# Final norm of the second token half: late square sums and the order of the last transposes on the tensor engine

A Trainium2 kernel in raw Bass, reviewed for correctness before it was run.

## The reference

~~~python
import jax, jax.numpy as jnp
from jax import lax
import numpy as np
D_MODEL = 1024
BATCH = 1
SEQ = 1024
DEPTH = 1
MEM_LEN = 256
D_MIX = D_MODEL
SB_HEAD_DIM = 64
SB_WIDTH = D_MIX // 2
SB_HEADS = SB_WIDTH // SB_HEAD_DIM
POOL_WIDTH = D_MIX - SB_WIDTH
POOL_WINDOWS = (2, 4, 8, 16)
POOL_GROUPS = len(POOL_WINDOWS)
POOL_GROUP_DIM = POOL_WIDTH // POOL_GROUPS
IN_COLS = 3 * SB_WIDTH + POOL_WIDTH
Q_BLOCK = 128
MEM_HEADS = 4
MEM_HEAD_DIM = D_MODEL // MEM_HEADS
D_FF = 256 * ((8 * D_MODEL // 3 + 255) // 256)
FFN_RESIDUAL_WEIGHT = 0.5
EPS = 1e-6
kernel_name = "hybrid_stickbreaking_pool_macaron_layer"
def rmsnorm(x, g):
    xf = x.astype(jnp.float32)
    xf = xf * lax.rsqrt(jnp.mean(xf * xf, axis=-1, keepdims=True) + EPS)
    return xf.astype(x.dtype) * g
def swiglu(h, w_gate, w_up, w_down):
    return (jax.nn.silu(h @ w_gate) * (h @ w_up)) @ w_down
def stick_breaking_attention(q, k, v):
    S = q.shape[2]
    scale = q.shape[-1] ** -0.5
    outs = []
    for i in range(S // Q_BLOCK):
        q0 = i * Q_BLOCK
        kv_len = q0 + Q_BLOCK
        q_blk = q[:, :, q0:kv_len]
        k_pre = k[:, :, :kv_len]
        v_pre = v[:, :, :kv_len]
        z = jnp.einsum("bhqd,bhkd->bhqk", q_blk, k_pre).astype(jnp.float32) * scale
        q_pos = q0 + jnp.arange(Q_BLOCK)
        k_pos = jnp.arange(kv_len)
        strict = k_pos[None, :] < q_pos[:, None]
        log_rest = jnp.where(strict, jax.nn.log_sigmoid(-z), 0.0)
        suffix = lax.cumsum(log_rest, axis=3, reverse=True) - log_rest
        a = jnp.where(strict, jnp.exp(jax.nn.log_sigmoid(z) + suffix), 0.0)
        outs.append(jnp.einsum("bhqk,bhkd->bhqd", a.astype(v.dtype), v_pre))
    return jnp.concatenate(outs, axis=2)
def causal_multiscale_pool(u):
    B, S, _ = u.shape
    uf = u.astype(jnp.float32).reshape(B, S, POOL_GROUPS, POOL_GROUP_DIM)
    cs = jnp.concatenate([jnp.zeros_like(uf[:, :1]), jnp.cumsum(uf, axis=1)], axis=1)
    pos = jnp.arange(S)
    pooled = []
    for g, w in enumerate(POOL_WINDOWS):
        hi = cs[:, 1:, g]
        lo = cs[:, jnp.maximum(pos + 1 - w, 0), g]
        count = jnp.minimum(pos + 1, w).astype(jnp.float32)
        pooled.append((hi - lo) / count[None, :, None])
    pooled = jnp.stack(pooled, axis=2)
    return (pooled - uf).astype(u.dtype)
def memory_cross_attention(h, mem_n, w_q, w_kv, w_o):
    B, S, _ = h.shape
    M = mem_n.shape[1]
    q = (h @ w_q).reshape(B, S, MEM_HEADS, MEM_HEAD_DIM)
    kv = (mem_n @ w_kv).reshape(B, M, 2, MEM_HEADS, MEM_HEAD_DIM)
    k, v = kv[:, :, 0], kv[:, :, 1]
    s = jnp.einsum("bshd,bmhd->bhsm", q, k).astype(jnp.float32) * (MEM_HEAD_DIM ** -0.5)
    p = jax.nn.softmax(s, axis=-1).astype(v.dtype)
    o = jnp.einsum("bhsm,bmhd->bshd", p, v).reshape(B, S, D_MODEL)
    return o @ w_o
def parallel_head_group_mixer(h, w_in, w_pool, pool_scale, w_out):
    B, S, _ = h.shape
    proj = h @ w_in
    q, k, v, u = jnp.split(proj, [SB_WIDTH, 2 * SB_WIDTH, 3 * SB_WIDTH], axis=-1)
    to_heads = lambda t: t.reshape(B, S, SB_HEADS, SB_HEAD_DIM).transpose(0, 2, 1, 3)
    o_sb = stick_breaking_attention(to_heads(q), to_heads(k), to_heads(v))
    o_sb = o_sb.transpose(0, 2, 1, 3).reshape(B, S, SB_WIDTH)
    pooled = causal_multiscale_pool(u)
    o_pool = jnp.einsum("bsgc,gcd->bsgd", pooled, w_pool).reshape(B, S, POOL_WIDTH) * pool_scale
    return jnp.concatenate([o_sb, o_pool], axis=-1) @ w_out
def setup_inputs(seed: int = 0) -> dict:
    key = jax.random.key(seed)
    ks = jax.random.split(key, 24)
    def dense(k, shape, fan_in):
        return jax.random.normal(k, shape, jnp.float32) * fan_in ** -0.5
    def gain(k, shape):
        return 1.0 + 0.02 * jax.random.normal(k, shape, jnp.float32)
    L, D = DEPTH, D_MODEL
    return {
        "x": jax.random.normal(ks[0], (BATCH, SEQ, D), jnp.float32),
        "mem": jax.random.normal(ks[1], (BATCH, MEM_LEN, D), jnp.float32),
        "ffn1_norm": gain(ks[2], (L, D)),
        "ffn1_w_gate": dense(ks[3], (L, D, D_FF), D),
        "ffn1_w_up": dense(ks[4], (L, D, D_FF), D),
        "ffn1_w_down": dense(ks[5], (L, D_FF, D), D_FF),
        "mix_norm": gain(ks[6], (L, D)),
        "w_in": dense(ks[7], (L, D, IN_COLS), D),
        "w_pool": dense(ks[8], (L, POOL_GROUPS, POOL_GROUP_DIM, POOL_GROUP_DIM), POOL_GROUP_DIM),
        "pool_scale": gain(ks[9], (L, POOL_WIDTH)),
        "w_out": dense(ks[10], (L, D_MIX, D), D_MIX),
        "mem_q_norm": gain(ks[11], (L, D)),
        "mem_kv_norm": gain(ks[12], (L, D)),
        "mem_w_q": dense(ks[13], (L, D, D), D),
        "mem_w_kv": dense(ks[14], (L, D, 2 * D), D),
        "mem_w_o": dense(ks[15], (L, D, D), D),
        "ffn2_norm": gain(ks[16], (L, D)),
        "ffn2_w_gate": dense(ks[17], (L, D, D_FF), D),
        "ffn2_w_up": dense(ks[18], (L, D, D_FF), D),
        "ffn2_w_down": dense(ks[19], (L, D_FF, D), D_FF),
        "final_norm": gain(ks[20], (D,)),
    }
def reference(x, mem, ffn1_norm, ffn1_w_gate, ffn1_w_up, ffn1_w_down, mix_norm, w_in, w_pool,
              pool_scale, w_out, mem_q_norm, mem_kv_norm, mem_w_q, mem_w_kv, mem_w_o,
              ffn2_norm, ffn2_w_gate, ffn2_w_up, ffn2_w_down, final_norm):
    for l in range(DEPTH):
        x = x + FFN_RESIDUAL_WEIGHT * swiglu(rmsnorm(x, ffn1_norm[l]), ffn1_w_gate[l], ffn1_w_up[l], ffn1_w_down[l])
        x = x + parallel_head_group_mixer(rmsnorm(x, mix_norm[l]), w_in[l], w_pool[l], pool_scale[l], w_out[l])
        x = x + memory_cross_attention(rmsnorm(x, mem_q_norm[l]), rmsnorm(mem, mem_kv_norm[l]),
                                       mem_w_q[l], mem_w_kv[l], mem_w_o[l])
        x = x + FFN_RESIDUAL_WEIGHT * swiglu(rmsnorm(x, ffn2_norm[l]), ffn2_w_gate[l], ffn2_w_up[l], ffn2_w_down[l])
    return rmsnorm(x, final_norm)
_drawn_inputs = setup_inputs
def setup_inputs(seed=0):
    import zlib
    import numpy as np
    out = dict(_drawn_inputs(seed))
    spreads = {}
    factors = {'ffn1_norm': 6.43,
     'mix_norm': 4.202,
     'pool_scale': 5.936,
     'mem_q_norm': 8.0,
     'mem_kv_norm': 8.0,
     'ffn2_norm': 22.798,
     'final_norm': 8.691}
    for name, (base, spread) in spreads.items():
        noise = np.random.default_rng([zlib.crc32(name.encode()), seed]).standard_normal(out[name].shape)
        drawn = base * np.exp(spread * noise) if base else spread * noise
        out[name] = __import__('jax').numpy.asarray(drawn.astype(out[name].dtype))
    for name, factor in factors.items():
        out[name] = (out[name] * factor).astype(out[name].dtype)
    return out
~~~

## The kernel before

This version passed the check below.

Parts that the change does not touch are left out, as marked.

~~~python
from contextlib import ExitStack
import concourse.bass as bass
from concourse import mybir
ALU = mybir.AluOpType
ACT = mybir.ActivationFunctionType
F32 = mybir.dt.float32
F32R = mybir.dt.float32r
AX_X = mybir.AxisListType.X
P = 128
HALF = 512
EPS = 1e-6
POOL_WINDOWS = (2, 4, 8, 16)
PAD = max(POOL_WINDOWS)
def layer_program(nc, x, mem, ffn1_norm, ffn1_w_gate, ffn1_w_up, ffn1_w_down, mix_norm, w_in, w_pool,
                  pool_scale, w_out, mem_q_norm, mem_kv_norm, mem_w_q, mem_w_kv, mem_w_o,
                  ffn2_norm, ffn2_w_gate, ffn2_w_up, ffn2_w_down, final_norm, out):
    _, SEQ, D = x.shape
    MEM = mem.shape[1]
    F = ffn1_w_gate.shape[2]
    DC = D // P
    TC = SEQ // P
    HT = HALF // P
    FC = F // P
    PAIRS = FC // 2
    MC = MEM // P
    SBW = D // 2
    HEADS = SBW // 64
    SB_SCALE = 64 ** -0.5
    MHEADS = 4
    HD = D // MHEADS // P
    MEM_SCALE = (D // MHEADS) ** -0.5
    NG = len(POOL_WINDOWS)
    PAIR_ORDER = (0, 3, 1, 2)
    AT_BLOCKS = 24
    AT_FIRST = {0: 16, 3: 0, 1: 16, 2: 0}
    assert D == 1024 and SEQ == 2 * HALF and PAIRS == 11 and MC == 2
    ctx = ExitStack()
    with ctx:
        def sb(name, shape, dt=F32, into=ctx):
            return into.enter_context(nc.sbuf_tensor(name, shape, dt))
        def sem(name):
            return ctx.enter_context(nc.semaphore(name))
        ARENA = 220
# ... lines 44 to 60 left out
        QC = DC // 2
# ... lines 62 to 64 left out
        ORDER = (1, 6, 7, 2, 5, 4, 3)
# ... lines 66 to 86 left out
        t_tmp = [{k: at(40 + 2 * n, f"t_tmp_{k}", [P, HALF]) for n, k in enumerate(("T1", "T3", "T2", "T4"))},
                 {"T1": diag, "T3": made_in[0]["s65"], "T2": made_in[1]["s65"], "T4": made_in[1]["s6"]}]
        x_rows = at(140, "x_rows", [P, TC, D])
        sr_hi = at(32, "sr_hi", [P, 4, HALF], F32R)
        sr_lo = at(40, "sr_lo", [P, 4, HALF], F32R)
# ... lines 92 to 116 left out
        r2 = laid(172,
                    [("v_all", [P, TC, SBW], F32)],
                    [("memT_hi", [P, DC, MEM], F32R), ("memT_lo", [P, DC, MEM], F32R),
                     ("mem_rows", [P, MC, D], F32), ("mem_tmp", [P, 2, MEM], F32),
# ... lines 121 to 158 left out
        PLACES = len(pool_hi)
# ... lines 160 to 162 left out
        BETAS = 5
# ... lines 164 to 169 left out
        var = sb("var", [P, 8, HT])
        x_sq = sb("x_sq", [P, TC])
        std = sb("std", [P, 8, HT])
        rstd = sb("rstd", [P, 8, 4, HT])
        mstat = sb("mstat", [P, 2, 4, HT])
        mvar = sb("mvar", [P, 8, MC])
        fstat = sb("fstat", [P, 8, TC])
        q_spill_hi = nc.dram_tensor("q_spill_hi", [SBW, SEQ], F32).ap()
        q_spill_lo = nc.dram_tensor("q_spill_lo", [SBW, SEQ], F32).ap()
        k_spill_hi = nc.dram_tensor("k_spill_hi", [SBW, SEQ], F32).ap()
        k_spill_lo = nc.dram_tensor("k_spill_lo", [SBW, SEQ], F32).ap()
        h_spill = nc.dram_tensor("h_spill", [2, F, HALF], F32).ap()
        ps = ctx.enter_context(nc.psum_tensor("ps", [P, 8, HALF], F32))
        s_const, s_counts = sem("s_const"), sem("s_counts")
        s_rows_in = sem("s_rows_in")
        s_gains_ps, s_gains = sem("s_gains_ps"), sem("s_gains")
        s_x_in = [sem(f"s_x_in{t}") for t in range(TC)]
        s_row_sq = sem("s_row_sq")
        s_xt_ps = sem("s_xt_ps")
# ... lines 189 to 200 left out
        BLOCKS = ("A11", "B11", "A21", "A22", "B12", "B22", "A12", "B21")
        p2_in = {k: [sem(f"p2_in_{k}_{g}") for g in range(3)] for k in BLOCKS}
        p2_sum, p2_hi, p2_lo, p2_step, p2_add = (
            sem("p2_sum"), sem("p2_hi"), sem("p2_lo"), sem("p2_step"), sem("p2_add"))
        GATE_W, UP_W, DOWN_W = ((ffn1_w_gate[0], ffn2_w_gate[0]), (ffn1_w_up[0], ffn2_w_up[0]),
                                (ffn1_w_down[0], ffn2_w_down[0]))
        NM = 2 * PAIRS
        MATS = NM - 2
        def nth_product(r, m, p):
            return 7 * (MATS * r + m - 2) + ORDER.index(p) + 1
        SUMS = (5, 6, 7, 3)
# ... lines 212 to 221 left out
        QUARTERS = ("c11", "c21", "c12", "c22")
        HOME = {"c11": "c11", "c21": "s6", "c12": "s1", "c22": "s7"}
# ... lines 224 to 232 left out
        NTH = {0: 0, 2: 1, 3: 2, 4: 3, 5: 4, 6: 5}
        TMADE, TSPLIT = ("T1", "T3", "T2", "T4"), ("T2", "T1", "T3", "T4")
        C_SLOT = {(0, 0, 0): 1, (0, 0, 1): 6, (0, 1, 0): 7, (0, 1, 1): 2,
                  (1, 0, 0): 5, (1, 0, 1): 4, (1, 1, 0): 3, (1, 1, 1): 8}
        C_BANK = {(0, 0, 0): 0, (0, 0, 1): 2, (1, 0, 0): 1, (1, 0, 1): 3,
                  (0, 1, 0): 4, (0, 1, 1): 5, (1, 1, 0): 6, (1, 1, 1): 2}
        FIRST_ORDER = (((0, 0), (1, 0), (0, 1), (1, 1)), ((0, 0), (0, 1), (1, 0), (1, 1)))
# ... lines 240 to 243 left out
        STEPS = 7 * PAIRS
        PRODUCTS = (1, 5, 6, 3, 7, 2, 4)
        USES = {1: ("A11", "B11", "A21"), 5: ("A21", "A22", "B12", "B11"), 6: ("A22", "A11", "B22", "B11"),
                3: ("A12", "A21", "B22"), 7: ("A11", "B22", "B12"), 2: ("A12", "B21"), 4: ("A22", "B21")}
        INTO = {1: (0, 1), 5: (1, 0), 6: (0, 0), 3: (0, 0), 7: (1, 0), 2: (0, 1), 4: (1, 1)}
        OPENS = (1, 5, 2)
        KH = (5, 6)
        steps2 = []
        for kh in range(2):
            for i, M_ in enumerate(PRODUCTS if kh == 0 else PRODUCTS[:5] + (4, 2)):
                for k in range(KH[kh]):
                    steps2.append((7 * kh + i, M_, kh, k if kh == 0 else (5, 0, 1, 2, 3, 4)[k], k))
        assert len(steps2) == STEPS
        first_of = [min(e for e in range(STEPS) if steps2[e][0] == g) for g in range(14)]
        last_of = [max(e for e in range(STEPS) if steps2[e][0] == g) for g in range(14)]
        LEAD, S3_LAG = 2, 3
        made_at, ring_at, ring_read = {}, {}, []
        for e in range(3, STEPS):
            if e + LEAD < STEPS:
                _, p, kh, slot, _ = steps2[e + LEAD]
                for what in {5: ("T1", "S1"), 6: ("S2", "T2"), 3: ("S4",), 7: ("T3",), 4: ("T4",)}.get(p, ()):
                    made_at[what, kh, slot] = len(made_at) + 1
                    if what in ("S1", "S4", "T3", "T4"):
                        ring_at[what, kh, slot] = len(ring_at)
                        ring_read.append(2 * (e + LEAD) + (1 if what[0] == "S" else 2))
            _, p, kh, slot, _ = steps2[e - S3_LAG]
            if p == 1:
                made_at["S3", kh, slot] = len(made_at) + 1
        MADE = len(made_at)
        def p2_made(r, what, kh, slot):
# ... lines 274 to 304 left out
        TILE_ORDER = {12: (1, 0, 2, 3)}
        ADDS_2 = []
        for g in range(14):
            ADDS_2.append([(j, INTO[steps2[first_of[g]][1]]) for j in TILE_ORDER.get(g, range(4))])
        adds_before = [sum(len(a) for a in ADDS_2[:g]) for g in range(15)]
        ADDS_ALL = adds_before[14]
        def added(r, g, j):
            return ADDS_ALL * r + adds_before[g] + max(n for n, a in enumerate(ADDS_2[g]) if a[0] == j) + 1
        def added_last(r, g, j, into):
# ... lines 314 to 322 left out
        def stepped(r, e, j=3):
            return 4 * (STEPS * r + e) + j + 1
        a_in = [sem("a_in0"), sem("a_in1")]
        a_hi, a_lo = sem("a_hi"), sem("a_lo")
        a_half = sem("a_half")
        a_out, a_ehi, a_free = sem("a_out"), sem("a_ehi"), sem("a_free")
        s_wsum, s_pooled, s_pads, s_pchain, s_dchain = (
            sem("s_wsum"), sem("s_pooled"), sem("s_pads"), sem("s_pchain"), sem("s_dchain"))
        s_wp_in, s_wp_hi, s_wp = sem("s_wp_in"), sem("s_wp_hi"), sem("s_wp")
        s_pl_hi, s_pl = sem("s_pl_hi"), sem("s_pl")
        s_spill = [sem("s_spill0"), sem("s_spill1")]
        s_stack = [[sem(f"s_stack{n}{g}") for g in range(2)] for n in range(2)]
        s_z, s_sig, s_scan = sem("s_z"), sem("s_sig"), sem("s_scan")
        s_neg, s_ident_r = sem("s_neg"), sem("s_ident_r")
        s_a = sem("s_a")
        s_aT_ps, s_aT, s_aT_dve = sem("s_aT_ps"), sem("s_aT"), sem("s_aT_dve")
        s_o, s_o_hi, s_o_free = sem("s_o"), sem("s_o_hi"), sem("s_o_free")
        b_in = [sem("b_in0"), sem("b_in1")]
        b_hi, b_lo = sem("b_hi"), sem("b_lo")
        b_half = sem("b_half")
        b_out, b_ehi, b_free = sem("b_out"), sem("b_ehi"), sem("b_free")
        s_mem_in, s_mem_sq, s_mem_chain, s_mem_scaled = (
            sem("s_mem_in"), sem("s_mem_sq"), sem("s_mem_chain"), sem("s_mem_scaled"))
        s_memT_ps, s_memT_tmp, s_memT_hi, s_memT = (
            sem("s_memT_ps"), sem("s_memT_tmp"), sem("s_memT_hi"), sem("s_memT"))
        s_S, s_mx, s_nmx, s_exp, s_rinv, s_prob = (
            sem("s_S"), sem("s_mx"), sem("s_nmx"), sem("s_exp"), sem("s_rinv"), sem("s_prob"))
        s_pT_ps, s_pT_hi, s_pT = sem("s_pT_ps"), sem("s_pT_hi"), sem("s_pT")
        s_fin_in, s_yT, s_ysq, s_fvar, s_fchain, s_fstd, s_y = (
            sem("s_fin_in"), sem("s_yT"), sem("s_ysq"), sem("s_fvar"), sem("s_fchain"), sem("s_fstd"), sem("s_y"))
        s_out = [sem("s_out0"), sem("s_out1")]
        s_late_sq, s_late_sum, s_late_two, s_late_tot = (
            sem("s_late_sq"), sem("s_late_sum"), sem("s_late_two"), sem("s_late_tot"))
        XN3_FIRST = DC - 1
        Y_BANK = (0, 2, 4, 6, 4, 6, 0, 2)
        LATE_SQ = (4, 5, 6, 7, 0, 1, 2, 3)
        LATE_BY_POOL, LATE_BANK = HT + 1, 3
        BC_BANK = (6, 7, 6, 3, 2, 3, 2, 7)
        TOT_BANK = {2: 0, 3: 1, 4: 0, 5: 1, 6: 0, 7: 1}
        X_BY_ACT, X_BY_DVE, X_BANKS = (6, 2, 7, 4, 5), (0, 1, 3), (1, 3, 4, 5)
        SQ_ORDER = {3: (5, 4, 6, 7, 0, 1, 2, 3)}
        def tok(half):
            return slice(half * HALF, (half + 1) * HALF)
        def cols(w, n):
            return w[:, n * P:(n + 1) * P].rearrange("(c p) m -> p c m", p=P)
        def wide_cols(w, n):
            rows = slice((n % 2) * D // 2, (n % 2 + 1) * D // 2)
            return w[rows, (n // 2) * 2 * P:(n // 2 + 1) * 2 * P].rearrange("(e p) m -> p e m", p=P)
        def wide(buf, slot):
            return buf[:, slot].rearrange("p c m -> p (c m)").rearrange("p (e m) -> p e m", m=2 * P)
        def v_rows(w, n):
            return w[n * 2 * P:(n + 1) * 2 * P, 0:SBW].rearrange("(e p) m -> p e m", p=P)
        def v_wide(buf, slot):
            return buf[:, slot].rearrange("p c m -> p (c m)").rearrange("p (e m) -> p e m", m=SBW)
        def plain(ap):
            return ap.bitcast(F32)
        POOL_FIRST, POOL_AMONG = 4, ((0, 1), (1, 2), (2, 3), (3, 4))
        wi = w_in[0]
        A_TILES = [("q", 0), ("k", 0), ("u", 0), ("q", 1), ("u", 1), ("k", 1), ("u", 2), ("q", 2), ("u", 3),
                   ("k", 2), ("v", 0), ("v", 1), ("v", 2), ("v", 3), ("q", 3), ("k", 3)]
        a_column = {"q": 0, "k": SBW, "v": 2 * SBW, "u": 3 * SBW}
        a_units, a_work, a_empty, a_done, u_done = [], [("pair", 0, 0), ("pair", 1, 2)], [], [], []
        for half in range(2):
            for n in range(2):
                a_units.append((*A_TILES[n], half))
                if half:
                    a_empty.append(("split", n + 2))
                    a_done.append(len(a_units))
                a_empty.append(("unit", len(a_units) - 1))
        late = []
        for n, (kind, j) in enumerate(A_TILES):
            if n < 2:
                continue
            k = len(a_units)
            if kind == "v":
                a_work.append(("wide", n, k))
                parts = range(TC) if j == 3 else ()
            else:
                a_work += [("unit", n, half, k + half) for half in range(2)]
                parts = range(2)
            a_units += [(kind, j, part) for part in parts]
            a_empty += [("unit", k + part) for part in parts]
            a_done.append(len(a_units) if parts else None)
            if n + 2 < len(A_TILES):
                a_empty.append(("split", n + 2))
            a_empty += late
            late = [("mean", j)] if kind == "u" else []
            if kind == "u":
                u_done.append(len(a_units))
        A_PROJ = len(a_units)
        a_units += [("pool", g, half) for g in range(NG) for half in range(2)]
# ... lines 414 to 421 left out
        for k, (kind, j, part) in enumerate(a_units):
            if kind == "v":
                bank = (part + 4) % TC
            else:
                bank, ring = 4 + ring, (ring + 1) % 4
# ... lines 427 to 439 left out
        B_STEPS = tiles("out0", 0, 1) + [("mem_rms",)] + tiles("out0", 1, 3) + [("memT",)] + tiles("out0", 3, DC)
# ... lines 441 to 458 left out
        B_TILES = [step for step in B_STEPS if step[0] == "tile"]
        b_tile = {step: n for n, step in enumerate(B_TILES)}
        ADDS = ("out0", "out1", "o0", "o1")
        b_first, b_hi_of, n_units, n_hi = {}, {}, 0, 0
        for step in B_STEPS:
# ... lines 464 to 467 left out
            for k in range(n_units, n_units + made):
                b_hi_of[k] = n_hi
                n_hi += step[0] == "PV" or step[1] not in ADDS
            n_units += made
        def pv_step(w):
            return ("PV", w // MHEADS, w % MHEADS)
        M = HEADS * TC
        W = M // 4
        def tile_at(m):
            return 2 * (m // (2 * TC)) + m // 2 % 2, 2 * PAIR_ORDER[m // 4 % (TC // 2)] + m % 2
        def group_at(w):
            return w // (TC // 2), PAIR_ORDER[w % (TC // 2)]
        turns_before = [0]
        for m in range(M):
# ... lines 482 to 490 left out
        STILL_BANK = a_bank[A_PROJ + 4]
        TURN_BANKS = [b for b in (4, 5, 6) if b != STILL_BANK]
# ... lines 493 to 502 left out
        def turned(nth):
            m, first = turn_of[nth]
            if by_dve(m, first):
                return s_aT_dve, copied(m, True)
            return s_aT, sum(not by_dve(k, f) for k, f in turn_of[:nth + 1])
        def aT_part(buf, m, lo_, hi_):
# ... lines 509 to 511 left out
        STICK_LAG, TURN_LAG, VALUE_LAG, OUT_LAG = 1, 4, 9, 11
# ... lines 513 to 516 left out
        EARLY = {5: 0, 4: 1, 3: 2}
        def adds_behind(r, e):
# ... lines 519 to 522 left out
            n = e - last_of[g] - after[g]
            at_once = 4 if g == 11 or (r == 1 and g == 12) else 2
            return [(g, *a) for a in ADDS_2[g][at_once * n:at_once * (n + 1)]]
        block = ctx.enter_context(nc.Block())
        @block.sync
        def _(sp):
# ... lines 529 to 608 left out
            raw_load(0, 0)
            for t in range(HT, TC):
                x_load(t)
            raw_load(0, 1)
            ffn_loads(0)
            def stack_load(h):
                if 2 <= h < 4:
                    sp.wait_ge(a_out, a_done[h - 4])
                elif h >= 4:
                    sp.wait_ge(s_z, 2 * TC * (h // 2 - 1))
                if h in (0, 2, HEADS - 2):
                    for slot in range(2):
# ... lines 621 to 623 left out
                for to, lower, upper in ((q_stack, q_spill_hi, q_spill_lo), (k_hi2, k_spill_hi, k_spill_hi),
                                         (k_lo2, k_spill_lo, k_spill_lo)):
                    sp.dma_start(plain(to[slot][0:64, g]), lower[rows, :]).then_inc(s_stack[slot][g], 16)
                    sp.dma_start(plain(to[slot][64:P, g]), upper[rows, :]).then_inc(s_stack[slot][g], 16)
            for n in range(len(A_TILES) + 4):
                if n == 4:
                    sp.wait_ge(p2_step, stepped(0, STEPS - 1))
# ... lines 631 to 653 left out
            for h in range(2, HEADS):
                stack_load(h)
            sp.wait_ge(s_z, M - 2 * TC)
            for n, (_, kind, j) in enumerate(B_TILES):
                if n >= 2:
# ... lines 659 to 684 left out
        def _(pool):
# ... lines 686 to 792 left out
            total = sq_all[:, LATE_SQ[0], :]
            for n in range(1, LATE_BY_POOL):
                pool.wait_ge(s_late_sq, n + 1)
                if n > 1:
                    pool.wait_ge(s_late_sum, n - 1)
                pool.tensor_tensor(total, total, sq_all[:, LATE_SQ[n], :], ALU.add).then_inc(s_late_sum, 1)
        @block.tensor
        def _(pe):
            def three(to, w_hi, w_lo, m_hi, m_lo, first, last, joins=False):
                pe.matmul(to, w_lo, m_hi, start=first, stop=False, skip_group_check=joins)
                pe.matmul(to, w_hi, m_lo, start=False, stop=False, skip_group_check=joins)
                return pe.matmul(to, w_hi, m_hi, start=False, stop=last, skip_group_check=joins)
            def norm_tot(q):
                pe.wait_ge(s_ssq, DC * (q - 1))
                half = q % 2
                if q == 2:
                    pe.wait_ge(p2_add, added(0, 10, 0))
                elif q == 3:
                    pe.wait_ge(p2_add, ADDS_ALL)
                for j in range(HT):
                    mm = pe.matmul(ps[:, TOT_BANK[q], 2 * j:2 * j + 2],
                                   sums_sq[q // 4][:, half * HALF + j * P:half * HALF + (j + 1) * P],
                                   ones[:, 0:2], start=True, stop=True)
                mm.then_inc(s_tot, 1)
            def norm_bc(q):
                pe.wait_ge(s_diag, q + 1)
                if q == 2:
                    pe.wait_ge(p2_add, added(0, 12, 1))
                pe.matmul(ps[:, BC_BANK[q], :], ones[:], diag[:], start=True, stop=True).then_inc(s_bc, 1)
            def pair(ways, ready, norm, together, between={}):
                def chunk(w, d):
# ... lines 824 to 857 left out
            def x_turns(lo_, hi_):
                for n in range(lo_, hi_):
# ... lines 860 to 863 left out
                    else:
                        pe.wait_ge(s_xt_a, len(X_BY_ACT) + n - 3)
                    for t in range(HT, TC):
                        if n == 0:
                            pe.wait_ge(s_x_in[t], 16)
                        x_turn(t, n, bank, t == TC - 1)
            def product(r, m, p):
                pe.wait_ge(p1_wlo, nth_product(r, m, p))
# ... lines 872 to 904 left out
            def first_pair(r):
# ... lines 906 to 931 left out
                if r == 0:
                    pe.wait_ge(s_xt_a, X_BY_ACT.index(BC_BANK[1]) + 1)
                    norm_bc(1)
                    x_turns(4, DC)
                    pe.wait_ge(s_xt_a, len(X_BY_ACT) + DC)
                else:
                    pe.wait_ge(s_var, 8)
# ... lines 939 to 957 left out
            def step_down(r, e):
                g, p, kh, _, k = steps2[e]
                pe.wait_ge(p2_lo, 2 * (STEPS * r + e) + 2)
                for j in range(HT):
                    if k == 0 and on_group[g] is not None:
                        pe.wait_ge(p2_add, added(r, on_group[g], j))
                    elif e == 0:
                        if j < 3:
                            pe.wait_ge(p1_comb, nth_comb(r, NM - 2, "c12"))
                        else:
                            pe.wait_ge(p1_h, nth_quarter(r, PAIRS - 1, "c11"))
                    elif g == 1 and k == 0:
                        pe.wait_ge(p1_comb, nth_comb(r, NM - 1, "c12"))
                    if r == 0 and g == 13 and k == 0 and j == 0:
                        pe.wait_ge(s_var, 3)
                    if r == 1 and g == 13 and k == 0:
                        pe.wait_ge(s_y, 2)
                    blk = slice(j * P, (j + 1) * P)
                    three(ps[:, bank2(g, j), :], sr_hi[:, e % 4, blk], sr_lo[:, e % 4, blk],
                          tr_hi[:, e % 4, :], tr_lo[:, e % 4, :], k == 0 and p in OPENS, k == KH[kh] - 1,
                          p not in OPENS).then_inc(p2_step, 1)
            def ffn(r):
                first_pair(r)
                for m in range(2, NM):
                    for p in ORDER:
                        product(r, m, p)
                for e in range(STEPS):
                    step_down(r, e)
                    if r == 0 and e == 68:
                        norm_tot(2)
                    if r == 0 and e == 72:
                        norm_bc(2)
                    if r == 1 and e == 66:
                        y_turn(0)
                        y_turn(1)
                    if r == 1 and e == 72:
                        y_turn(2)
                        y_turn(3)
            def y_turn(t, parts=(0, 1)):
                if t < HT:
                    pe.wait_ge(p2_add, ADDS_ALL + adds_before[12 if t < 2 else 13])
                for part in parts:
                    for c in range(4 * part, 4 * part + 4):
                        mm = pe.transpose(ps[:, Y_BANK[t] + part, (c % 4) * P:(c % 4 + 1) * P],
                                          xT[:, c, t * P:(t + 1) * P], ident[:])
                if len(parts) == 2 or (parts == (0,)) == (t != TC - 1):
                    mm.then_inc(s_yT, 1)
            def late_sums():
                for j in range(HT):
                    for n in (0, LATE_BY_POOL, DC - 1):
                        mm = pe.matmul(ps[:, LATE_BANK, 2 * j:2 * j + 2],
                                       sq_all[:, LATE_SQ[n], j * P:(j + 1) * P], ones[:, 0:2],
                                       start=n == 0, stop=n == DC - 1)
                return mm
            pe.wait_ge(s_gains, 1)
            ffn(0)
            def a_emptied(k):
                if a_after[k]:
                    pe.wait_ge(a_free, a_after[k])
            for step in a_work:
                if step[0] == "pair":
                    _, half, k = step
                    if half == 0:
                        pe.wait_ge(p2_add, max(added(0, 12, 3), added(0, 12, 0)))
                    pair([(ps[:, a_bank[k + n], :], lambda d, n=n: wa_hi[:, n, d, :],
                           lambda d, n=n: wa_lo[:, n, d, :], a_out, half) for n in range(2)],
                         [(a_lo, 1), (a_lo, 2)], 2 + half, DC if half == 0 else DC // 2,
                         {4: [lambda: norm_tot(3)], 6: [lambda: norm_bc(3)]} if half == 0 else {})
                elif step[0] == "unit":
                    _, n, half, k = step
                    pe.wait_ge(a_lo, n + 1)
                    a_emptied(k)
                    for d in range(DC):
                        mm = three(ps[:, a_bank[k], :], wa_hi[:, n % 2, d, :], wa_lo[:, n % 2, d, :],
                                   a_hi_t[half][:, d, :], a_lo_t[half][:, d, :], d == 0, d == DC - 1)
                    mm.then_inc(a_out, 1)
                else:
                    _, n, k = step
                    j = A_TILES[n][1]
                    pe.wait_ge(a_lo, n + 1)
                    for t in range(TC):
                        if j == 0:
                            a_emptied(k + t)
                        for e in range(2):
                            d = 2 * j + e
                            tt = slice(t % HT * P, (t % HT + 1) * P)
                            mm = three(ps[:, a_bank[k + t], :], a_hi_t[t // HT][:, d, tt], a_lo_t[t // HT][:, d, tt],
                                       v_wide(wa_hi, n % 2)[:, e], v_wide(wa_lo, n % 2)[:, e],
                                       d == 0, d == DC - 1)
# ... lines 1047 to 1051 left out
            def pool_map(k):
# ... lines 1053 to 1055 left out
                three(ps[:, a_bank[k], :], wp_hi[:, g, :], wp_lo[:, g, :],
                      pool_hi[(k - A_PROJ) % PLACES], pool_lo[(k - A_PROJ) % PLACES], True, True).then_inc(a_out, 1)
            for k in pool_first:
                pool_map(k)
            def scores(m):
                h, i = tile_at(m)
                slot, g = (h // 2 + 1) % 2, h % 2
                if m % (2 * TC) in (0, 2):
                    pe.wait_ge(s_stack[slot][g], 96 * (h // 4 + 1))
                queries = q_stack[slot][:, g, i * P:(i + 1) * P]
# ... lines 1066 to 1068 left out
                for lo in range(0, n, HALF):
                    keys = slice(lo, min(n, lo + HALF))
                    z = ps[:, z_bank[m][0] + lo // HALF, 0:keys.stop - lo]
                    pe.matmul(z, queries, k_lo2[slot][:, g, keys], start=True, stop=False)
                    if keys.stop == n:
                        pe.matmul(ps[:, z_bank[m][0] + lo // HALF, i * P - lo:n - lo], ident_r, neg,
                                  start=False, stop=False)
                    mm = pe.matmul(z, queries, k_hi2[slot][:, g, keys], start=False, stop=True)
                mm.then_inc(s_z, 1)
            def turn(m):
# ... lines 1079 to 1086 left out
            def values(w, part):
                hp, b = group_at(w)
                if part == 0:
                    pe.wait_ge(s_aT, copied(4 * w + 3, False))
                    if b >= 2:
                        pe.wait_ge(s_aT_dve, copied(4 * w + 3, True))
                    if w:
                        pe.wait_ge(s_o_free, w)
# ... lines 1095 to 1152 left out
            for s in range(M + OUT_LAG):
                if s < M:
                    scores(s)
                if s < len(pool_among):
                    for k in pool_among[s]:
                        pool_map(k)
                if s == TURN_LAG:
                    pe.wait_ge(a_free, len(a_units))
                if 0 <= s - TURN_LAG < M:
                    turn(s - TURN_LAG)
# ... lines 1163 to 1167 left out
            pe.wait_ge(s_aT, copied(M - 1, False))
            pe.wait_ge(s_aT_dve, copied(M - 1, True))
            pe.wait_ge(s_o_free, W - 4)
            for step in B_STEPS:
# ... lines 1172 to 1195 left out
                        tt = slice(t * P, (t + 1) * P)
                        for e in range(HD):
                            c = HD * h + e
                            mm = three(ps[:, t // 2, (t % 2) * MEM:(t % 2 + 1) * MEM],
                                       mq_hi[:, c, tt], mq_lo[:, c, tt], mk_hi[:, c, :], mk_lo[:, c, :],
                                       e == 0, e == HD - 1)
                    mm.then_inc(s_S, 1)
                elif step[0] == "T":
                    _, half, h = step
                    w = half * MHEADS + h
                    pe.wait_ge(s_prob, w + 1)
                    if w >= 1:
                        pe.wait_ge(s_pT, w)
                    for m in range(MC):
                        for t in range(HT):
                            mm = pe.transpose(ps[:, 2 + m, t * P:(t + 1) * P],
                                              prob[:, w % 2, t, m * P:(m + 1) * P], ident[:])
                    mm.then_inc(s_pT_ps, 1)
                elif step[0] == "PV":
                    _, half, h = step
                    w = half * MHEADS + h
                    pe.wait_ge(s_pT, w + 1)
                    for e in range(HD):
                        pe.wait_ge(b_free, k - 3)
                        ch = slice((HD * h + e) * P, (HD * h + e + 1) * P)
                        for m in range(MC):
                            mm = three(ps[:, 4 + k % 4, :], mv_hi[:, m, ch], mv_lo[:, m, ch],
                                       pT_hi[:, m, :], pT_lo[:, m, :], m == 0, m == MC - 1)
                        mm.then_inc(b_out, 1)
                        k += 1
            ffn(1)
            for t in (4, 5):
                pe.wait_ge(s_y, t - 1)
                y_turn(t, (1,))
            pe.wait_ge(p2_add, added(1, 13, 1))
            y_turn(6, (1,))
            pe.wait_ge(p2_add, 2 * ADDS_ALL)
            y_turn(4, (0,))
            pe.wait_ge(s_late_sum, LATE_BY_POOL - 1)
            pe.wait_ge(s_late_two, 1)
            pe.wait_ge(s_late_sq, DC)
            late_sums().then_inc(s_late_tot, 1)
            y_turn(5, (0,))
            y_turn(6, (0,))
            y_turn(7, (0,))
            pe.wait_ge(s_fvar, HT + 1)
            y_turn(7, (1,))
        @block.scalar
        def _(act):
            def copy(to, src, scale=1.0):
                return act.activation(to, src, ACT.Copy, scale=scale)
            def square(q, c):
                nth = DC * (q - 2) + c
                if nth >= 2:
                    act.wait_ge(s_ssq, nth - 1)
                chunk = SQ_ORDER[q][c] if q in SQ_ORDER else c
                act.activation(squares[q // 4][:, nth % 2], xT[:, chunk, tok(q % 2)], ACT.Square).then_inc(s_sq, 1)
            def norm_std(q):
                act.wait_ge(s_var, q + 1)
                act.activation(std[:, q, :], var[:, q, :], ACT.Sqrt).then_inc(s_std, 1)
            def xn_hi(q, c):
                act.wait_ge(s_xn_tmp, DC * NTH[q] + c + 1)
                if q in (0, 6):
                    copy(t_hi["B11" if c < QC else "B21"][:, c % QC, :], b_keep[0][:, c, :]).then_inc(s_xn_hi, 1)
                else:
                    copy(a_hi_t[q % 2][:, c, :], xn_tmp[:, c % 2]).then_inc(s_xn_hi, 1)
            def weight_hi(r, m, p):
                if p in (1, 2, 4):
                    act.wait_ge(p1_in[m % 2], 32 * (PAIRS * r + m // 2 + 1))
                    src = wide_block(raw_block(m, p))
                else:
                    act.wait_ge(p1_sum, nth_sum(r, m, p))
                    src = st_at(m, p)
                if m > 2:
                    act.wait_ge(p1_done, nth_product(r, m - 1, p))
                copy(wide_block(w_hi[p][:]), src).then_inc(p1_whi, 1)
            def first_hi(r, which, n):
                i, j = FIRST_ORDER[which][n]
                act.wait_ge(p1_in[which], 32 * (PAIRS * r + 1))
                copy(wide_block(w_hi[C_SLOT[which, i, j]][:]),
                     wide_block(raw_in[which][:, i, QC * j:QC * (j + 1), :])).then_inc(c_whi, 1)
            def second_hi(r, n):
                act.wait_ge(t_b, 8 * r + n + 1)
# ... lines 1279 to 1427 left out
            def behind1(e):
                for n in {63: (0, 1), 64: (2, 3)}.get(e, ()):
                    act.wait_ge(p2_add, added(0, 10, n))
                    square(2, n)
                if e in (55, 57):
                    a_weight((e - 55) // 2)
                for n in {68: (4, 5), 69: (6, 7)}.get(e, ()):
                    act.wait_ge(p2_add, added(0, 11, n - 4))
                    square(2, n)
                if e == 72:
# ... lines 1438 to 1440 left out
            def square_x22(n):
                act.wait_ge(p2_add, added(0, 12, SQ_ORDER[3][n] - HT))
                square(3, n)
            ffn(0, behind1)
# ... lines 1445 to 1448 left out
            for n in range(HT):
                act.wait_ge(p2_add, added(0, 13, n))
                square(3, HT + n)
                if n > 1:
# ... lines 1453 to 1618 left out
            def row_std(t):
                act.wait_ge(s_fvar, t + 1)
                act.activation(fstat[:, 2, t:t + 1], fstat[:, 1, t:t + 1], ACT.Sqrt).then_inc(s_fstd, 1)
            def behind2(e):
# ... lines 1623 to 1632 left out
            for n, c in enumerate(LATE_SQ):
                act.wait_ge(p2_add, added(1, 12 + n // HT, n % HT))
                act.activation(sq_all[:, c, :], xT[:, c, tok(1)], ACT.Square).then_inc(s_late_sq, 1)
            act.wait_ge(s_fvar, HT + 1)
            act.activation(fstat[:, 2, HT:TC], fstat[:, 1, HT:TC], ACT.Sqrt).then_inc(s_fstd, 1)
        @block.vector
        def _(dve):
# ... lines 1640 to 1712 left out
            def second(r):
# ... lines 1714 to 1717 left out
                for n in range(DC):
                    if r == 0:
                        dve.wait_ge(s_xt_a, len(X_BY_ACT) + n + 1)
                    dve.scalar_tensor_tensor(out=b_keep[1][:, n, :], in0=xT[:, n, tok(1)],
                                             scalar=gains[:, gain + n:gain + n + 1], in1=ps[:, BC_BANK[q], :],
# ... lines 1723 to 1845 left out
            def add(r, g, j, into):
# ... lines 1847 to 1849 left out
                if added_last(r, g, j, into):
                    dve.wait_ge(p2_add, added_last(r, g, j, into))
                dve.scalar_tensor_tensor(out=to, in0=ps[:, bank2(g, j), :], scalar=0.5, in1=to, op0=ALU.mult,
                                         op1=ALU.add).then_inc(p2_add, 1)
            def ffn(r, behind):
                for m in range(2, NM):
# ... lines 1856 to 1878 left out
            def row_var(t):
                dve.wait_ge(s_ysq, t + 1)
                dve.tensor_scalar(fstat[:, 1, t:t + 1], fstat[:, 0, t:t + 1], 1.0 / D, EPS, ALU.mult,
                                  ALU.add).then_inc(s_fvar, 1)
            def final_rows(t):
                dve.wait_ge(s_fstd, t + 1)
# ... lines 1885 to 2148 left out
            for j, into in ADDS_2[13]:
                add(1, 13, j, into)
            dve.wait_ge(s_late_sq, DC - 1)
            two = sq_all[:, LATE_SQ[LATE_BY_POOL], :]
            dve.tensor_tensor(two, two, sq_all[:, LATE_SQ[LATE_BY_POOL + 1], :], ALU.add).then_inc(s_late_two, 1)
            dve.wait_ge(s_late_tot, 1)
            dve.tensor_scalar(fstat[:, 1, HT:TC], ps[:, LATE_BANK, 0:2 * HT:2], 1.0 / D, EPS, ALU.mult,
                              ALU.add).then_inc(s_fvar, 1)
            dve.wait_ge(s_fstd, HT + 1)
            newton(fstat[:, 1, HT:TC], fstat[:, 2, HT:TC], [fstat[:, i, HT:TC] for i in (3, 4, 5, 6)], s_fchain,
# ... lines 2159 to 2165 left out
_INS = ["x", "mem", "ffn1_norm", "ffn1_w_gate", "ffn1_w_up", "ffn1_w_down", "mix_norm", "w_in", "w_pool",
        "pool_scale", "w_out", "mem_q_norm", "mem_kv_norm", "mem_w_q", "mem_w_kv", "mem_w_o",
        "ffn2_norm", "ffn2_w_gate", "ffn2_w_up", "ffn2_w_down", "final_norm"]
def kernel(**inputs):
# ... lines 2170 to 2174 left out
    for name in _INS:
        a = np.ascontiguousarray(inputs[name])
        arrays[f"in_{name}"] = a
        args.append(nc.dram_tensor(f"in_{name}", a.shape, mybir.dt.from_np(a.dtype), kind="ExternalInput").ap())
    shape = arrays["in_x"].shape
    args.append(nc.dram_tensor("out_y", shape, F32, kind="ExternalOutput").ap())
# ... lines 2181 to 2184 left out
~~~

## The change

The change shortens the kernel tail by starting the cross-partition sum of squares for the second token half sooner. Each of its three partial sums goes to the tensor engine as soon as that partial is ready, with its own wait. The sums move to PSUM bank 2, which the last down-projection group frees before bank 3, so they no longer sit behind the remaining adds and a transpose. Because bank 2 then holds the sums, the two halves of the last row tile's transpose swap places: the half in bank 3 goes first, and the half in bank 2 waits until the variance has been read.

~~~diff
--- before.py
+++ after.py
@@ -355,9 +355,9 @@
             sem("s_late_sq"), sem("s_late_sum"), sem("s_late_two"), sem("s_late_tot"))
         XN3_FIRST = DC - 1
         Y_BANK = (0, 2, 4, 6, 4, 6, 0, 2)
         LATE_SQ = (4, 5, 6, 7, 0, 1, 2, 3)
-        LATE_BY_POOL, LATE_BANK = HT + 1, 3
+        LATE_BY_POOL, LATE_BANK = HT + 1, 2
         BC_BANK = (6, 7, 6, 3, 2, 3, 2, 7)
         TOT_BANK = {2: 0, 3: 1, 4: 0, 5: 1, 6: 0, 7: 1}
         X_BY_ACT, X_BY_DVE, X_BANKS = (6, 2, 7, 4, 5), (0, 1, 3), (1, 3, 4, 5)
         SQ_ORDER = {3: (5, 4, 6, 7, 0, 1, 2, 3)}
@@ -999,16 +999,23 @@
                 for part in parts:
                     for c in range(4 * part, 4 * part + 4):
                         mm = pe.transpose(ps[:, Y_BANK[t] + part, (c % 4) * P:(c % 4 + 1) * P],
                                           xT[:, c, t * P:(t + 1) * P], ident[:])
-                if len(parts) == 2 or (parts == (0,)) == (t != TC - 1):
+                if 0 in parts:
                     mm.then_inc(s_yT, 1)
             def late_sums():
-                for j in range(HT):
-                    for n in (0, LATE_BY_POOL, DC - 1):
+                for n in (0, LATE_BY_POOL, DC - 1):
+                    if n == 0:
+                        pe.wait_ge(s_late_sum, LATE_BY_POOL - 1)
+                    elif n == LATE_BY_POOL:
+                        pe.wait_ge(s_late_two, 1)
+                    else:
+                        pe.wait_ge(s_late_sq, DC)
+                    for j in range(HT):
                         mm = pe.matmul(ps[:, LATE_BANK, 2 * j:2 * j + 2],
                                        sq_all[:, LATE_SQ[n], j * P:(j + 1) * P], ones[:, 0:2],
-                                       start=n == 0, stop=n == DC - 1)
+                                       start=n == 0 and j == 0, stop=n == DC - 1,
+                                       skip_group_check=True)
                 return mm
             pe.wait_ge(s_gains, 1)
             ffn(0)
             def a_emptied(k):
@@ -1228,19 +1235,17 @@
                 pe.wait_ge(s_y, t - 1)
                 y_turn(t, (1,))
             pe.wait_ge(p2_add, added(1, 13, 1))
             y_turn(6, (1,))
+            pe.wait_ge(p2_add, added(1, 13, 2))
+            late_sums().then_inc(s_late_tot, 1)
             pe.wait_ge(p2_add, 2 * ADDS_ALL)
             y_turn(4, (0,))
-            pe.wait_ge(s_late_sum, LATE_BY_POOL - 1)
-            pe.wait_ge(s_late_two, 1)
-            pe.wait_ge(s_late_sq, DC)
-            late_sums().then_inc(s_late_tot, 1)
             y_turn(5, (0,))
             y_turn(6, (0,))
+            y_turn(7, (1,))
+            pe.wait_ge(s_fvar, HT + 1)
             y_turn(7, (0,))
-            pe.wait_ge(s_fvar, HT + 1)
-            y_turn(7, (1,))
         @block.scalar
         def _(act):
             def copy(to, src, scale=1.0):
                 return act.activation(to, src, ACT.Copy, scale=scale)
~~~

## The check

The check is the build for the chip, then a run in the instruction-level simulator with its race detector on. The run must end, and the outputs must be finite and agree with the reference within bounds. The ways it can end:

A. it passes
B. a data race: two accesses to the same memory (SBUF, PSUM or DRAM) that nothing orders, a PSUM bank conflict among them
C. a semaphore race: a wait that different increments can meet, or an increment or clear that is not ordered with a wait and can change what the wait sees
D. deadlock or hang: instructions wait on each other for ever, whether the build finds the cycle, the simulator stops, or the run times out
E. NaN or inf turns up in an output or on the way
F. wrong values: finite, but they differ from the reference by more than the check allows
G. a read of memory that was never written or still holds another tile's data, or an access out of bounds
H. the build refuses the kernel: no space, an operand or instruction that the hardware rules do not allow, or a check of the builder such as low-precision accumulation
I. the chip stops the program with an error

## The review, before the run

**Accumulation in the shared bank (highest risk).** The loop now runs `n` outside and `j` inside, so four accumulations are open at once in bank 2, at columns 0:2, 2:4, 4:6 and 6:8. With `start=n == 0` as before, the starts of j = 1..3 would only clear bits, and in this order each clear would land before its own accumulation. The new code uses `start=n == 0 and j == 0`.

The Trainium skill's PSUM page says that a starting matmul clears written-bits over the whole 2 KiB bank in the quadrants it writes. A later non-starting matmul overwrites where the bit is clear and adds where it is set. All outputs span 128 partitions, so all four quadrants are cleared.
- n = 0: j = 0 clears and overwrites; j = 1..3 find clear bits and overwrite group 13's leftovers.
- n = 5 and n = 7: every j adds.

No second start follows, so nothing is lost. The columns are disjoint. `skip_group_check=True` has a precedent in `three(..., joins)`, though there only on non-starting matmuls. Each column pair gets `stop` at n = 7.

**Bank 2 before the sums.** Its last users are rows of `y_turn(1)` (banks 2 and 3) and group 13. `pe.wait_ge(s_y, 2)` stands before group 13. The new `pe.wait_ge(p2_add, added(1, 13, 2))` covers the DVE read of tile 2 if `bank2(13, 2)` is 2.

`bank2` is not shown, and this is the place to trust least. The evidence supports the identity for this group: `y_turn(6, (1,))` writes bank 1 after `added(1, 13, 1)`, and the r = 0 wait on `s_var` at j = 0 protects `TOT_BANK[2] = 0`. Group 13 has no `TILE_ORDER` entry, so its adds run 0, 1, 2, 3. DVE alone raises `p2_add`, in order. While PE writes bank 2, DVE may still read bank 3, which is a different bank.

**Bank 2 after the sums.** DVE reads `ps[:, LATE_BANK, 0:2 * HT:2]` after `s_late_tot`, then raises `s_fvar` to 4 + 1 = 5. PE waits for `HT + 1` = 5 before `y_turn(7, (0,))`, which writes bank 2. The constant is shared by writer and reader, so both moved together.

**Bank 3.** `y_turn(7, (1,))` no longer waits for `s_fvar`. Bank 3 now holds only group 13's tile 3, and `2 * ADDS_ALL` precedes it.

**Operands of each partial.**
- n = 0: Pool makes four adds (n = 1..4), and PE waits for `LATE_BY_POOL - 1` = 4. The ACT writes are ordered through Pool's own waits.
- n = 5: DVE raises `s_late_two` after `s_late_sq` >= 7.
- n = 7: PE waits for `s_late_sq` >= 8, so chunk 3 is written.

**`s_yT` counts.** With `if 0 in parts`, tiles 0..3 raise once each with both parts, tiles 4..6 raise on part 0, and tile 7 raises on part 0, now its second half. The total stays 8, in tile order. Each increment comes after both halves in PE program order.

**Deadlock.** `late_sums` now precedes `y_turn(4, (0,))`, so nothing feeding it may need `s_yT` >= 5.
- DVE runs group 13's adds, then, after `s_late_sq` >= 7, `two`, then waits for `s_late_tot`, with nothing else between.
- ACT's eight squares wait only for `p2_add`.
- Pool's loop waits only for `s_late_sq` and `s_late_sum`.

The `s_y` waits of tiles 4 and 5 were already ahead of the sums. No cycle appears.

**Other transposes, safe.** `y_turn(4)`, `(5)` and `(6)` part 0 write banks 4, 6 and 0 after `2 * ADDS_ALL`. Chunks 4..7 for tile 7 come from group 12, which is complete by then.

**Numerics, safe.** Each row still sums total, then two, then the last square in fp32, in the old order.

Remaining doubt: the hidden `bank2` map (a race), a builder objection to the starting matmul with the skipped group check, and wrong sums if the clear were narrower than a bank.

A 0.90, B 0.03, C 0.01, D 0.01, E 0.005, F 0.025, G 0.005, H 0.01, I 0.005
Forecast: A

## The result

The version passed the check. It also gave the right result on a Trainium2 chip.

## An earlier try

An earlier version of this change failed with a data race:

~~~text
PsumBankConflict: PSUM bank conflict (core 0): PE WRITE(ps) and the earlier DVE READ(ps) both use PSUM bank 3, partitions 0-31, and nothing orders them: the earlier instruction is DVE instruction #1776 and engine PE is only synchronized with DVE instructions through #1774. Two engines may not access one 2048-byte PSUM bank within the same 32-partition quadrant at the same time, reads included and whether or not their bytes overlap (here partitions 0-127 on DVE and 0-127 on PE): the bank is one single-ported RAM per partition and the hardware does not arbitrate. On trn2 the NEFF runs to completion and NRT reports TRAINIUM_NC_ERROR_TYPE_PSUM_COLLISION (NRT_EXEC_COMPLETED_WITH_ERR, code 1004), a colliding read can return corrupted data and a colliding Activation or DVE write is mostly dropped; measured for every pairing of a PE write, an Activation read or write and a DVE read or write in one block, clean across quadrants and across banks. Order the two with a semaphore wait, or put them on different banks. (neuron-cc's scheduler fences such pairs, in a pass concourse does not run; Tile serializes the accesses to each PSUM bank.)
[cut]
~~~

From that version to this one:

~~~diff
--- before.py
+++ after.py
@@ -350,19 +350,19 @@
         s_pT_ps, s_pT_hi, s_pT = sem("s_pT_ps"), sem("s_pT_hi"), sem("s_pT")
         s_fin_in, s_yT, s_ysq, s_fvar, s_fchain, s_fstd, s_y = (
             sem("s_fin_in"), sem("s_yT"), sem("s_ysq"), sem("s_fvar"), sem("s_fchain"), sem("s_fstd"), sem("s_y"))
         s_out = [sem("s_out0"), sem("s_out1")]
         s_late_sq, s_late_sum, s_late_two, s_late_tot = (
             sem("s_late_sq"), sem("s_late_sum"), sem("s_late_two"), sem("s_late_tot"))
         XN3_FIRST = DC - 1
         Y_BANK = (0, 2, 4, 6, 4, 6, 0, 2)
         LATE_SQ = (4, 5, 6, 7, 0, 1, 2, 3)
-        LATE_BY_POOL, LATE_BANK = HT + 1, 3
+        LATE_BY_POOL, LATE_BANK = HT + 1, 2
         BC_BANK = (6, 7, 6, 3, 2, 3, 2, 7)
         TOT_BANK = {2: 0, 3: 1, 4: 0, 5: 1, 6: 0, 7: 1}
         X_BY_ACT, X_BY_DVE, X_BANKS = (6, 2, 7, 4, 5), (0, 1, 3), (1, 3, 4, 5)
         SQ_ORDER = {3: (5, 4, 6, 7, 0, 1, 2, 3)}
         def tok(half):
             return slice(half * HALF, (half + 1) * HALF)
         def cols(w, n):
             return w[:, n * P:(n + 1) * P].rearrange("(c p) m -> p c m", p=P)
         def wide_cols(w, n):
@@ -994,19 +994,19 @@
                         y_turn(2)
                         y_turn(3)
             def y_turn(t, parts=(0, 1)):
                 if t < HT:
                     pe.wait_ge(p2_add, ADDS_ALL + adds_before[12 if t < 2 else 13])
                 for part in parts:
                     for c in range(4 * part, 4 * part + 4):
                         mm = pe.transpose(ps[:, Y_BANK[t] + part, (c % 4) * P:(c % 4 + 1) * P],
                                           xT[:, c, t * P:(t + 1) * P], ident[:])
-                if len(parts) == 2 or (parts == (0,)) == (t != TC - 1):
+                if 0 in parts:
                     mm.then_inc(s_yT, 1)
             def late_sums():
                 for n in (0, LATE_BY_POOL, DC - 1):
                     if n == 0:
                         pe.wait_ge(s_late_sum, LATE_BY_POOL - 1)
                     elif n == LATE_BY_POOL:
                         pe.wait_ge(s_late_two, 1)
                     else:
                         pe.wait_ge(s_late_sq, DC)
@@ -1230,26 +1230,27 @@
                                        pT_hi[:, m, :], pT_lo[:, m, :], m == 0, m == MC - 1)
                         mm.then_inc(b_out, 1)
                         k += 1
             ffn(1)
             for t in (4, 5):
                 pe.wait_ge(s_y, t - 1)
                 y_turn(t, (1,))
             pe.wait_ge(p2_add, added(1, 13, 1))
             y_turn(6, (1,))
+            pe.wait_ge(p2_add, added(1, 13, 2))
             late_sums().then_inc(s_late_tot, 1)
             pe.wait_ge(p2_add, 2 * ADDS_ALL)
             y_turn(4, (0,))
             y_turn(5, (0,))
             y_turn(6, (0,))
+            y_turn(7, (1,))
+            pe.wait_ge(s_fvar, HT + 1)
             y_turn(7, (0,))
-            pe.wait_ge(s_fvar, HT + 1)
-            y_turn(7, (1,))
         @block.scalar
         def _(act):
             def copy(to, src, scale=1.0):
                 return act.activation(to, src, ACT.Copy, scale=scale)
             def square(q, c):
                 nth = DC * (q - 2) + c
                 if nth >= 2:
                     act.wait_ge(s_ssq, nth - 1)
                 chunk = SQ_ORDER[q][c] if q in SQ_ORDER else c
~~~

## Which parts matter

Each of these was run through the same check:

- the change without its part at lines 359 to 359 (from `LATE_BY_POOL, LATE_BANK = HT + 1, 3`) of the kernel before: failed with a data race ("PsumBankConflict: PSUM bank conflict (core 0): PE WRITE(ps) and the earlier DVE READ(ps) both use PSUM bank 3, partitions 0-31, and nothing orders them: the earlier instruction is DVE instruction #1776 and engine PE is only synchronized with DVE instructions through #1775. Two engines may not access one 2048-byte PSUM bank within the same 32-partition quadrant at the same time, reads included and whether or not their bytes overlap (here partitions 0-127 on DVE and 0-127 on PE): the bank is one single-ported RAM per partition and the hardware does not arb")
- the change without its part at lines 1003 to 1010 (from `if len(parts) == 2 or (parts == (0,)) == (t != TC - 1):`) of the kernel before: failed with a data race ("RaceCondition: Single-core race (core 0) / READ(sq_all) without proper synchronization with prior op WRITE(sq_all) which is Pool instruction #429, but this READ is only synchronized with Pool instructions through #425. / Prior Instruction I-2057 :  PL TensorTensor wait:S[s_late_sum]>=3 out=[dt.float32@sq_all_set+2048:[[4096, 128], [1, 512]]] in=[dt.float32@sq_all_set+2048:[[4096, 128], [1, 512]], dt.float32@sq_all_set:[[4096, 128], [1, 512]]] op=AluOpType.add  update:S[s_late_sum]++1")
- the change without its part at lines 1232 to 1242 (from `pe.wait_ge(p2_add, 2 * ADDS_ALL)`) of the kernel before: failed with a data race ("PsumBankConflict: PSUM bank conflict (core 0): DVE READ(ps) and the earlier PE WRITE(ps) both use PSUM bank 2, partitions 0-31, and nothing orders them: the earlier instruction is PE instruction #9161 and engine DVE is only synchronized with PE instructions through #9149. Two engines may not access one 2048-byte PSUM bank within the same 32-partition quadrant at the same time, reads included and whether or not their bytes overlap (here partitions 0-127 on PE and 0-127 on DVE): the bank is one single-ported RAM per partition and the hardware does not arbi")

## Why

**Bank 2 before the sums.** The first matmul of `late_sums` opens a bank that group 13's adds have just read. Those adds run on DVE in tile order and raise `p2_add`.

Two failing runs number them. The earlier try used `LATE_BANK` 3 behind `pe.wait_ge(p2_add, added(1, 13, 1))`. PE was synchronized through DVE #1774, and the clashing bank 3 read was #1776. The final version with only the bank put back to 3 also has `pe.wait_ge(p2_add, added(1, 13, 2))`. PE then reached #1775, and #1776 clashed again.

One step of the wait moved one DVE instruction. So #1774, #1775 and #1776 fit the adds of tiles 1, 2 and 3, with tile 3 in bank 3. Bank 3 is free only after the last add. Bank 2, if it is tile 2's (`bank2` is not shown), is free one add earlier, which is the wait the code has, and that version passed. Bank 2 without that wait was not run; by this count PE would stop at #1774 and the read by tile 2's add would be open.

**Bank 2 after the sums.** DVE reads `ps[:, LATE_BANK, 0:2 * HT:2]` and raises `s_fvar`. PE waits with `pe.wait_ge(s_fvar, HT + 1)` before `y_turn(7, (0,))`, the half that writes bank 2.

The run without the reordering shows the need. DVE's bank 2 read was synchronized with PE through #9149, and the clashing write was #9161. In that order three half turns of four transposes, tiles 5, 6 and 7, follow the sums. That is 12 instructions, so #9161 fits the last transpose of tile 7's half in bank 2. Moving the constant with the old order kept was therefore not enough; the half that writes bank 2 had to come after DVE's read, and swapping the halves puts it behind the existing `s_fvar` wait.

**Bank 3.** `y_turn(7, (1,))` now goes first. It stands behind `pe.wait_ge(p2_add, 2 * ADDS_ALL)`, so tile 3's add has finished.

**Operands.** The caller's three waits moved into `late_sums`. With the hunk at 1003 to 1010 left out, no wait guards the operands. The detector names Pool #429, the add that waits for `S[s_late_sum]>=3`. That is the fourth add (n = 4), which brings the count to `LATE_BY_POOL - 1` = 4. The wait at n = 0 orders it. The other partials have `s_late_two` and `s_late_sq`.

**Open accumulations.** With n outside and j inside, four column pairs are open in one bank. `start=n == 0 and j == 0` clears the bank's written-bits once. The other three first matmuls find clear bits and overwrite; later ones add.

Keeping `start=n == 0` would have been the small slip. The start of j = 1 would clear j = 0's bits, and so on. At n = 5 the pairs j = 0, 1, 2 would be overwritten and lose the total of five squares; only j = 3 would keep it. That was not run.

**`s_yT`.** Under the old condition tile 7 raises after part 1, which now comes first, so its reader would be released before bank 2's half is written. `if 0 in parts` raises after the later half. This was left out only together with the operand waits, whose race was reported, so no run isolates it.

**No cycle.** In DVE's code group 13's adds and `s_late_two` precede its wait on `s_late_tot`. In PE's code the sums wait for those two signals, Pool's `s_late_sum` and ACT's `s_late_sq`, and in the lines shown none of these is raised behind a wait on `s_late_tot`.

**Not settled.** No timing is shown. `s_late_two` stands after all of DVE's adds, so of the twelve matmuls of the sums only the four at n = 0 can precede the last add.

## On a chip

The PSUM skill page says a starting matmul clears written-bits over the whole bank in the quadrants it writes, and that the chip raises no error when one group clears another's bits, so what the check says of the single start among four open sums rests on the simulator following that rule. The chip run reported above gave the right result, so this use held there. How the ordering behaves over many chip runs is not shown.

## The review in hindsight

The forecast was right. The deciding step was taking bank 2 from both sides: `pe.wait_ge(p2_add, added(1, 13, 2))` before the sums, and `pe.wait_ge(s_fvar, HT + 1)` before `y_turn(7, (0,))` after them. The runs with a part left out show that, with the rest of the change in place, neither the new bank nor the new order can be dropped. The doubt about `bank2` was placed well, and the instruction numbers #1774 to #1776 now support the guess for tile 3.

One step misleads: "With `start=n == 0` as before, the starts of j = 1..3 would only clear bits, and in this order each clear would land before its own accumulation." It looks only at a start's own columns. A start clears the whole bank, so j = 1..3 would clear the bits of earlier pairs that are still open, and n = 5 would overwrite their totals. The review's own next paragraph states the rule that shows this. The verdict on the code as written is unaffected, but the sentence makes the `j == 0` term look optional.

## What to carry to other kernels

When work is moved ahead of other engines' last reads, count which read frees each PSUM bank and match the wait to that bank; one add too early was a bank conflict here. When a result moves to another bank, also check that everything that later writes that bank is ordered after the result's last read, because the new bank with the old order conflicted as well. When accumulations that ran one after another in the same bank and quadrants become interleaved, check that their columns are disjoint, that the one start comes first and covers the quadrants they write, and that no later start clears the bits of a sum still open, since the PSUM skill page gives the clear the width of the whole bank.
